# A change to a kernel

A Trainium2 kernel in Tile. Each change is traced through the code before it is run; then its result is given, and at the end why.

## The inputs

From the reference program:

~~~python
D_MODEL = 1024
BATCH = 1
SEQ = 256
DEPTH = 2
DEC_BATCH = 8
DEC_SEQ = 16
PAST_LEN = 512
CHUNK = 64
N_A_LAYERS = DEPTH // 2
N_B_LAYERS = DEPTH - N_A_LAYERS
SSM_EXPAND = 2
SSM_INNER = SSM_EXPAND * D_MODEL
SSM_HEAD_DIM = 64
SSM_HEADS = SSM_INNER // SSM_HEAD_DIM
SSM_STATE = 128
SSM_GROUPS = 8
SSM_HEADS_PER_GROUP = SSM_HEADS // SSM_GROUPS
CONV_WIDTH = 4
CONV_DIM = SSM_INNER + 2 * SSM_GROUPS * SSM_STATE
SSM_IN_DIM = SSM_INNER + CONV_DIM + SSM_HEADS
WINDOW = 128
WIN_CHUNKS = WINDOW // CHUNK
ATTN_HEADS = 16
KV_HEADS = 4
ATTN_HEAD_DIM = 64
Q_PER_KV = ATTN_HEADS // KV_HEADS
KV_DIM = KV_HEADS * ATTN_HEAD_DIM
PEER_HEADS = 8
PEER_NKEYS = 128
PEER_EXPERTS = PEER_NKEYS * PEER_NKEYS
PEER_QDIM = 256
PEER_HALF = PEER_QDIM // 2
PEER_TOPK = 16
PEER_TOKEN_BLOCK = 128
EPS = 1e-6
kernel_name = 'yoco_ssd_swa_sink_peer_stream_step'
~~~

The reference program's inputs, by name, type and shape:

~~~text
x_prompt: float32 [1, 256, 1024]
x_sample: float32 [8, 16, 1024]
state_ssm: float32 [1, 8, 32, 64, 128]
state_conv: float32 [1, 8, 3, 4096]
cache_k_win: float32 [8, 128, 4, 64]
cache_v_win: float32 [8, 128, 4, 64]
norm_mix: float32 [2, 1024]
norm_ffn: float32 [2, 1024]
norm_kv: float32 [1024]
norm_final: float32 [1024]
m_w_in: float32 [1, 1024, 6176]
m_conv_w: float32 [1, 4, 4096]
m_conv_b: float32 [1, 4096]
m_dt_bias: float32 [1, 32]
m_a_log: float32 [1, 32]
m_d_skip: float32 [1, 32]
m_norm: float32 [1, 2048]
m_w_out: float32 [1, 2048, 1024]
a_w_kv: float32 [1024, 512]
a_b_kv: float32 [512]
a_w_q: float32 [1, 1024, 1024]
a_b_q: float32 [1, 1024]
a_sinks: float32 [1, 16]
a_w_o: float32 [1, 1024, 1024]
a_b_o: float32 [1, 1024]
p_w_q: float32 [2, 1024, 2048]
p_sub_k1: float32 [2, 128, 128]
p_sub_k2: float32 [2, 128, 128]
p_u: float32 [2, 16384, 1024]
p_v: float32 [2, 16384, 1024]
~~~

## The kernel

This version passes the check below. Parts that the changes do not touch are left out, as marked.

~~~python
from contextlib import ExitStack, contextmanager
from itertools import chain
import concourse.bass as bass
import concourse.tile as tile
from concourse import mybir
from concourse.masks import make_identity
from concourse._compat import with_exitstack
F32 = mybir.dt.float32
F32R = mybir.dt.float32r
I32 = mybir.dt.int32
U32 = mybir.dt.uint32
BF16 = mybir.dt.bfloat16
AF = mybir.ActivationFunctionType
OP = mybir.AluOpType
AX = mybir.AxisListType
P = 128
D = 1024
KD = D // P
NB = 3
NP = 256
NT = NB * P
NSEQ = 8
TS = 16
EPS = 1e-6
INNER = 2048
HEADS = 32
GROUPS = 8
PH = 8
TOPK = 16
NKEY = 128
NEG = -1.0e30
LOWEST = -3.0e38
PADP = 3 + NP
SEG = 3 + TS
XPW = PADP + NSEQ * SEG
CVW = XPW - 3
ACT_W = 4
VLAG = 19
TAIL = 2
EARLY_W = (16, 24)
DONE = (2, 0, 1)
GLAG = 3
AHEAD = (0, 0)
DELAY = (2, 8)
EARLY = (4, 1)
RATES = (0.8, 1.15, 1.15, 1.15)
@with_exitstack
def encoder_step(ctx: ExitStack, tc: tile.TileContext, t_in, t_out):
    nc = tc.nc
    sync, act, dve, pool, pe = nc.sync, nc.scalar, nc.vector, nc.gpsimd, nc.tensor
    n_names = [0]
    def T(pl, shape, dt=F32, tag=None, bufs=None):
        n_names[0] += 1
        return pl.tile(shape, dt, tag=tag, name=f"{tag}_{n_names[0]}", **({} if bufs is None else {"bufs": bufs}))
    const = ctx.enter_context(tc.tile_pool(name="const", bufs=1))
    stream = ctx.enter_context(tc.tile_pool(name="stream", bufs=3))
    small = ctx.enter_context(tc.tile_pool(name="small", bufs=2))
    psum = ctx.enter_context(tc.tile_pool(name="psum", bufs=1, space=bass.MemoryType.PSUM))
    dram = ctx.enter_context(tc.tile_pool(name="dram", bufs=1, space=bass.MemoryType.DRAM))
    pin = tc.keep_in_program_order
    def bank(shape):
        return T(psum, shape, F32, tag="bank", bufs=8)
    def brow(src_ap, n, pl, tag):
        t = T(pl, [P, n], F32, tag=tag)
        sync.dma_start(t, bass.AP(tensor=src_ap.tensor, offset=src_ap.offset, ap=[[0, P], [1, n]]))
        return t
    ident = T(const, [P, P], F32, tag="ident")
    make_identity(nc, ident)
    iota = T(const, [P, P], F32, tag="iota")
    pool.iota(iota, pattern=[[1, P]], base=0, channel_multiplier=0, allow_small_or_imprecise_dtypes=True)
    mhalf = T(const, [P, NB], F32, tag="mhalf")
    pool.memset(mhalf, -0.5)
    gcol = T(const, [P, 5, KD], F32, tag="gcol")
    sync.dma_start(gcol, t_in["g_cols"])
    iob = T(const, [P, P, 4], BF16, tag="iob")
    dve.tensor_copy(iob, iota.unsqueeze(2).to_broadcast([P, P, 4]))
    same_q = T(const, [P, 8], F32, tag="same_q")
    same_t = T(const, [P, 16], F32, tag="same_t")
    dve.tensor_reduce(same_q, ident.rearrange("p (q i) -> p q i", i=16), axis=AX.X, op=OP.add)
    dve.tensor_reduce(same_t, ident.rearrange("p (q i) -> p i q", i=16), axis=AX.X, op=OP.add)
    def split(hi, lo, raw, scale=None):
        hi32 = hi.bitcast(F32)
        if scale is None:
            act.copy(hi, raw)
            dve.tensor_tensor(lo, raw, hi32, op=OP.subtract)
        else:
            act.activation(hi, raw, AF.Copy, scale=scale)
            dve.scalar_tensor_tensor(lo, raw, scale, hi32, op0=OP.mult, op1=OP.subtract)
        return hi, lo
    def load_raw(src, n=D):
        raw = T(stream, [P, n], F32, tag="raw")
        sync.dma_start(raw, src)
        return raw
    def load_split(src, n=D):
        return split_raw(load_raw(src, n), n)
    def split_raw(raw, n=D):
        hi = T(stream, [P, n], F32R, tag="hi", bufs=2)
        lo = T(stream, [P, n], F32R, tag="lo", bufs=2)
        return split(hi, lo, raw)
    def gemm_cols(ps, wt, xhi, xlo, c0, c1):
        whi, wlo = wt
        for k in range(KD):
            s = slice(k * P, (k + 1) * P)
            pe.matmul(ps, whi[:, s], xhi[:, k, c0:c1], start=(k == 0), stop=False)
            pe.matmul(ps, whi[:, s], xlo[:, k, c0:c1], start=False, stop=False)
            pe.matmul(ps, wlo[:, s], xhi[:, k, c0:c1], start=False, stop=(k == KD - 1))
    def gemm_rows(accs, terms, first, last):
        for b, halves in enumerate(accs):
            n = halves[0].shape[-1]
            for i, ((whi, wlo), xhi, xlo) in enumerate(terms):
                st, sp = first and i == 0, last and i == len(terms) - 1
                for x, w, s_, e_ in ((xhi(b), whi, st, False), (xhi(b), wlo, False, False), (xlo(b), whi, False, sp)):
                    for hf, ps in enumerate(halves):
                        mm = pe.matmul(ps, x, w[:, hf * n:(hf + 1) * n], start=s_, stop=e_)
                        if len(terms) > 1:
                            pin(mm)
    def gemm_row_loop(accs, terms):
        held, n = [], 0
        for term, more in terms:
            held.append(term)
            if more >= TAIL or more == 0:
                gemm_rows(accs, held, n == 0, more == 0)
                held, n = [], n + 1
    def rstd_of(h, junk, order=range(NB)):
        ss = T(small, [P, NB], F32, tag="ss")
        r = T(small, [P, NB], F32, tag="rstd")
        for b in order:
            c = slice(b, b + 1)
            sq = act.activation(junk(b), h[:, b], AF.Square, accum_out=ss[:, c])
            dve.tensor_scalar(ss[:, c], ss[:, c], 1.0 / D, EPS, op0=OP.mult, op1=OP.add)
            pool.tensor_tensor(r[:, c], ss[:, c], mhalf[:, c], op=OP.pow)
        after["act"] = sq
        return r
    after = {}
    @contextmanager
    def behind():
        with ExitStack() as c:
            for i in after.values():
                c.enter_context(tc.issue_after(i.ins))
            yield
    def normed_T(pls, xn, h, r, gis, use, order):
        outs = [(T(pl, [P, KD, NT], F32R, tag=f"xhi{i}"), T(pl, [P, KD, NT], F32R, tag=f"xlo{i}"))
                for i, pl in enumerate(pls)]
        for b in order:
            after["dve"] = dve.tensor_scalar(xn[:, b], h[:, b], r[:, b:b + 1], None, op0=OP.mult)
        for k in range(KD):
            ps = bank([P, NT])
            for b in order:
                pe.transpose(ps[:, b * P:(b + 1) * P], xn[:, b, k * P:(k + 1) * P], ident)
            for (hi, lo), gi in zip(outs, gis):
                split(hi[:, k], lo[:, k], ps, scale=gcol[:, gi, k:k + 1])
            use(k, outs)
        return outs
    hold = {}
    def open_h():
        hold["pool"] = tc.tile_pool(name="resid", bufs=1, side="right")
        hold["h"] = T(hold["pool"].__enter__(), [P, NB, D], F32, tag="h")
        return hold["h"]
    def close_h():
        hold.pop("pool").__exit__(None, None, None)
    def mamba(h_src):
        with ExitStack() as c:
            one = c.enter_context(tc.tile_pool(name="m1", bufs=1))
# ... lines 164 to 166 left out
            y_pool = c.enter_context(tc.tile_pool(name="my", bufs=1))
            xp_pool = c.enter_context(tc.tile_pool(name="mx", bufs=1))
            xhi = T(xp_pool, [P, KD, NT], F32R, tag="xhi")
            xlo = T(xp_pool, [P, KD, NT], F32R, tag="xlo")
            early = {ci: load_raw(t_in["w_in"][ci]) for ci in EARLY_W}
            wdt = T(one, [P, KD, HEADS], F32, tag="wdt")
            sync.dma_start(wdt, t_in["w_dt"])
            wdh = T(one, [P, KD, HEADS], F32R, tag="wdh")
            wdl = T(one, [P, KD, HEADS], F32R, tag="wdl")
            with tc.tile_pool(name="mxn", bufs=1) as xn_pool:
                xn = T(xn_pool, [P, NB, D], F32, tag="xn")
# ... lines 178 to 181 left out
                pr = bank([P, NT])
                for k in range(KD):
                    ps = bank([P, NT])
                    for b in range(NB):
                        pe.transpose(ps[:, b * P:(b + 1) * P], xn[:, b, k * P:(k + 1) * P], ident)
                    split(xhi[:, k], xlo[:, k], ps, scale=gcol[:, 0, k:k + 1])
                for k in range(KD):
                    pe.matmul(pr[:HEADS], wdh[:, k], xhi[:, k], start=(k == 0), stop=False)
                    pe.matmul(pr[:HEADS], wdl[:, k], xhi[:, k], start=False, stop=False)
                    pe.matmul(pr[:HEADS], wdh[:, k], xlo[:, k], start=False, stop=(k == KD - 1))
            two = c.enter_context(tc.tile_pool(name="m2", bufs=2))
            convw = T(one, [P, 32, 4], F32, tag="convw")
# ... lines 194 to 218 left out
            CMS = []
# ... lines 220 to 222 left out
            if True:
                def steps():
                    fi = T(one, [P, P], I32, tag="fi")
                    pool.iota(fi, pattern=[[1, 8], [0, 16]], base=0, channel_multiplier=0)
                    pi = T(one, [P, 1], I32, tag="pi")
                    pool.iota(pi, pattern=[[0, 1]], base=0, channel_multiplier=1)
                    ps4 = T(one, [P, 1], I32, tag="ps4")
                    dve.tensor_scalar(ps4, pi, 4, None, op0=OP.arith_shift_right)
# ... lines 231 to 234 left out
                    same = T(one, [P, P], F32, tag="same")
                    dve.tensor_scalar(same, fif, seqf, None, op0=OP.is_equal)
                    dve.tensor_scalar(seqm, iota[:, :NSEQ], seqf, None, op0=OP.is_equal)
                    ones = T(one, [P, P], F32, tag="ones")
                    pool.memset(ones, 1.0)
# ... lines 240 to 245 left out
                    for b in range(NB):
                        dve.tensor_scalar(msk[:, b], tri if b < 2 else tri_s, -NEG, NEG, op0=OP.mult, op1=OP.add)
                    tris, sames = (tri, tri, tri_s), (ones, ones, same)
                    raw = T(one, [HEADS, NT], F32, tag="dtraw")
                    act.copy(raw, pr[:HEADS])
                    pz = bank([P, NB, HEADS])
                    for b in range(NB):
                        pe.transpose(pz[:, b], raw[:, b * P:(b + 1) * P], ident[:HEADS, :HEADS])
                    zz, u, s, q, w = [T(one, [P, NB, HEADS], F32, tag=f"sp{i}") for i in range(5)]
                    dve.tensor_tensor(zz, pz, dtb[:, None, :].to_broadcast([P, NB, HEADS]), op=OP.add)
# ... lines 256 to 314 left out
                def heads(ap):
                    return ap.rearrange("p (r d) -> p r d", d=64)
                class Group:
                    def __init__(self, g):
                        self.g = g
                        self.hs = slice(4 * g, 4 * g + 4)
                    def fetch(self):
                        g = self.g
                        self.ab = T(two, [P, 4, NB, P], F32, tag="ab")
                        src = rows[4 * g:4 * g + 4]
                        sync.dma_start(self.ab, bass.AP(tensor=src.tensor, offset=src.offset,
                                                        ap=[[0, P], [1, 4 * NB * P]]))
                        self.s0 = T(two, [P, NSEQ, 256], F32, tag="s0")
                        sync.dma_start(self.s0, t_in["state_ssm"][g])
                        self.dg = T(two, [P, 2, P], F32, tag="dg", bufs=1)
                        for j in range(2):
                            pool.tensor_scalar(self.dg[:, j], ident, dsk[:, 2 * g + j:2 * g + j + 1], None, op0=OP.mult)
                    def b_tile(self):
                        self.BT = T(two, [P, NT], F32, tag="BT")
                        conv_tile(16 + self.g, self.BT)
                    def c_tile(self):
                        self.CT = T(two, [P, NT], F32, tag="CT")
                        conv_tile(24 + self.g, self.CT)
                        self.CM = CMS[self.g % 2]
                        src = self.CT[:, NP:].rearrange("p (s w t) -> p w s t", w=2, t=TS)
                        for w in range(2):
                            pool.tensor_copy(self.CM[:, w, :, w], src[:, w])
                    def x_tile(self, j):
                        if j == 0:
                            self.xs = T(two, [P, 2, NT], F32, tag="xs", bufs=1)
                        conv_tile(2 * self.g + j, self.xs[:, j])
# ... lines 346 to 381 left out
                    def tokens(self):
                        self.xdt = T(two, [P, NB, 256], F32, tag="xdt", bufs=1)
                        self.xde = T(two, [P, NB, 256], F32, tag="xde", bufs=1)
                        for b in range(NB):
                            px = bank([P, 256])
                            for j in range(2):
                                pe.transpose(px[:, j * P:(j + 1) * P], self.xs[:, j, b * P:(b + 1) * P], ident)
                            for o, sc in ((self.xdt, dt), (self.xde, ddt)):
                                dve.tensor_tensor(heads(o[:, b]), heads(px),
                                                  sc[:, b, self.hs].unsqueeze(2).to_broadcast([P, 4, 64]), op=OP.mult)
                    def states(self):
                        self.st = st = T(two, [P, 2, 256], F32, tag="st")
                        pst = bank([P, 2, 256])
                        for b in range(2):
                            pe.matmul(pst[:, b], self.Bt[:, b], self.xde[:, b], start=True, stop=True)
                        act.copy(st[:, 0], pst[:, 0])
                        dve.tensor_tensor(heads(st[:, 1]), heads(st[:, 0]),
                                          dec1[:, self.hs].unsqueeze(2).to_broadcast([P, 4, 64]), op=OP.mult)
                        dve.tensor_tensor(st[:, 1], st[:, 1], pst[:, 1], op=OP.add)
# ... lines 401 to 429 left out
                    def turn(self):
                        for j in range(2):
                            ct = 2 * self.g + j
                            pt = bank([P, NT])
                            for b in range(NB):
                                pe.transpose(pt[:, b * P:(b + 1) * P], self.y[:, b, j * P:(j + 1) * P], ident)
                            split(yhi[:, ct], ylo[:, ct], pt, scale=ng[:, ct:ct + 1])
                    def carry(self):
                        s0 = self.s0
                        dve.tensor_tensor(s0.rearrange("p s (r d) -> p s r d", d=64),
                                          s0.rearrange("p s (r d) -> p s r d", d=64),
                                          decS[:, :, self.hs].unsqueeze(3).to_broadcast([P, NSEQ, 4, 64]), op=OP.mult)
                        pss = [bank([P, 2, 256]) for _ in range(4)]
                        for i in range(NSEQ):
                            pe.matmul(pss[i // 2][:, i % 2], self.Bt[:, 2 + i], self.xde[:, 2], start=True, stop=True)
                        for k in range(4):
                            dve.tensor_tensor(s0[:, 2 * k:2 * k + 2], s0[:, 2 * k:2 * k + 2], pss[k], op=OP.add)
                    def store(self):
                        sync.dma_start(t_out["pr_ssm"][:, self.g * 256:(self.g + 1) * 256], self.st[:, 1])
                        sync.dma_start(t_out["sm_ssm"][self.g], self.s0)
                gs = []
                for g in range(GROUPS):
                    G_ = Group(g)
# ... lines 453 to 512 left out
    def attention():
        with ExitStack() as c:
            one = c.enter_context(tc.tile_pool(name="a1", bufs=1))
            two = c.enter_context(tc.tile_pool(name="a2", bufs=2))
# ... lines 517 to 551 left out
            xpool = c.enter_context(tc.tile_pool(name="ax", bufs=1))
            kctx = tc.tile_pool(name="akx", bufs=1)
# ... lines 554 to 557 left out
            def kv_block(k, outs):
                khi, klo = outs[0]
                with behind():
                    wt = load_split(t_in["w_kv"][k * P:(k + 1) * P, :], 512)
                gemm_rows(accs, [(wt, lambda b: khi[:, k, b * P:(b + 1) * P],
                                  lambda b: klo[:, k, b * P:(b + 1) * P])],
                          k == 0, k == KD - 1)
            (khi, klo), (qhi, qlo) = normed_T((kpool, xpool), xn, h, r, (4, 1), kv_block, DONE)
            kctx.__exit__(None, None, None)
            def q_tile(ct):
                ps = bank([P, NT])
                gemm_cols(ps, load_split(t_in["w_q"][ct]), qhi, qlo, 0, NT)
                act.activation(qT[:, ct], ps, AF.Identity, bias=bq[:, ct:ct + 1])
                n, g2 = divmod(ct, 2)
                for half in range(2):
                    dve.tensor_copy(qs[:, :, n, 2 * g2 + half],
                                    qT[64 * half:64 * half + 64, ct, NP:].rearrange("p (s t) -> p s t", t=TS))
# ... lines 575 to 578 left out
            for n in range(4):
                ps = bank([P, NT])
                for r2 in range(2):
                    for b in range(NB):
                        pe.matmul(ps[64 * r2:64 * r2 + 64, b * P:(b + 1) * P], kv[:, b, n * 64:(n + 1) * 64], ident,
                                  start=True, stop=True)
                act.copy(kT[:, n], ps)
            sync.dma_start(t_out["pr_k"], kv[:, 1, 0:256])
            sync.dma_start(t_out["pr_v"], kv[:, 1, 256:512])
# ... lines 588 to 591 left out
            def softmax(sm, sink, nsink, nh, nk):
# ... lines 593 to 599 left out
                for i in range(nh):
                    act.activation(sm[:, i], sm[:, i], AF.Exp, bias=nm[:, i:i + 1], scale=0.125,
                                   accum_out=den[:, i:i + 1])
                dve.tensor_tensor(den, den, es, op=OP.add)
# ... lines 604 to 606 left out
            P_, PT = {}, {}
            LAG = 4
            def scores(u):
                kind, i, n, par = u
                sm = T(two, [P, 512], F32, tag="sm", bufs=LAG + 2)
                if kind == "p":
                    nk = (P, NP)[i]
                    hf = slice(64 * par, 64 * par + 64)
                    ps = bank([P, 2, nk])
                    for j in range(2):
                        pe.matmul(ps[:, j], qT[hf, 2 * n + j, i * P:(i + 1) * P], kT[hf, n, 0:nk],
                                  start=True, stop=True)
                    sm = sm[:, :2 * nk].rearrange("p (n k) -> p n k", k=nk)
                    dve.tensor_tensor(sm, ps, (mask0, mask1)[i].unsqueeze(1).to_broadcast([P, 2, nk]), op=OP.add)
                    softmax(sm, snk[:, 4 * n + par:4 * n + 4:2], nsnk[:, 4 * n + par:4 * n + 4:2], 2, nk)
                else:
                    ps = bank([P, NP])
                    for h2 in range(2):
# ... lines 625 to 631 left out
            def transposes(u):
                sm = P_.pop(u)
                nh, nkb = sm.shape[1], sm.shape[2] // P
                pt = bank([P, nh, nkb, P])
                for j in range(nh):
                    for kb in range(nkb):
                        pe.transpose(pt[:, j, kb], sm[:, j, kb * P:(kb + 1) * P], ident)
                pT = T(two, [P, 512], F32, tag="pT", bufs=4)[:, :nh * nkb * P].rearrange(
                    "p (n k q) -> p n k q", k=nkb, q=P)
                act.copy(pT, pt)
                PT[u] = pT
            def values(u):
                kind, i, n, par = u
                if kind == "p":
                    if par == 0:
                        return
                    pT = (PT.pop((kind, i, n, 0)), PT.pop(u))
                    nkb = (1, 2)[i]
                    for j in range(2):
                        po = bank([P, P])
                        for h2 in range(2):
                            for kb in range(nkb):
                                pe.matmul(po[64 * h2:64 * h2 + 64, :], kv[:, kb, 256 + n * 64:256 + (n + 1) * 64],
                                          pT[h2][:, j, kb], start=(kb == 0), stop=(kb == nkb - 1))
                        act.copy(oT[:, 2 * n + j, i * P:(i + 1) * P], po)
                else:
                    pT = PT.pop(u)
                    po = bank([P, 2, 2, TS])
                    for h2 in range(2):
                        vs = slice((2 * n + h2) * 64, (2 * n + h2) * 64 + 64)
                        for g2 in range(2):
                            for kb in range(2):
                                v = cv[:, i, vs] if kb == 0 else kv[:, 2, 256 + vs.start:256 + vs.stop]
                                rhs = pT[:, 0, kb, 64 * h2:64 * h2 + 64].rearrange(
                                    "p (a b t) -> p b a t", b=2, t=TS)[:, g2]
                                pe.matmul(po[64 * g2:64 * g2 + 64, h2], v, rhs, start=(kb == 0), stop=(kb == 1))
                    act.copy(oT[:, 4 * n:4 * n + 4, NP + i * TS:NP + (i + 1) * TS], po.rearrange("p n a t -> p (n a) t"))
            todo = []
            for n in range(4):
# ... lines 671 to 688 left out
            with tc.tile_pool(name="a3", bufs=1) as late:
# ... lines 690 to 693 left out
                accs = [[bank([P, 512]) for _ in range(2)] for _ in range(NB)]
                gemm_row_loop(accs, (((load_split(t_in["w_o"][ct * P:(ct + 1) * P, :]),
                                       lambda b, ct=ct: ohi[:, ct, b * P:(b + 1) * P],
                                       lambda b, ct=ct: olo[:, ct, b * P:(b + 1) * P]), 7 - ct) for ct in range(8)))
                for b in range(NB):
                    for hf in range(2):
                        hh = h[:, b, hf * 512:(hf + 1) * 512]
                        dve.tensor_tensor(hh, hh, accs[b][hf], op=OP.add)
    def peer(l):
        with ExitStack() as c:
            one = c.enter_context(tc.tile_pool(name="p1", bufs=1))
            eidU = T(one, [P, 8, 16], I32, tag="eidU")
            e1T = T(one, [P, NP], BF16, tag="e1T")
            e2T = T(one, [P, NP], BF16, tag="e2T")
            e2n = T(one, [P, NP], F32, tag="e2n")
            g3 = T(one, [P, 3, NP], BF16, tag="g3")
            gT = T(one, [P, NT], F32, tag="gT")
            eidT = T(one, [P, P], I32, tag="eidT")
            HE = NKEY // 2
            gpools = [c.enter_context(tc.tile_pool(name="pg0", bufs=1))]
            G = [T(gpools[0], [P, HE, NP], F32, tag="G0"), None]
            qp = tc.tile_pool(name="pq", bufs=1)
            qpool = qp.__enter__()
            sk = T(qpool, [P, 2, P], F32, tag="sk")
            sync.dma_start(sk, t_in["sub_k"][l])
            qhi = T(qpool, [P, KD, NT], F32R, tag="qhi")
            qlo = T(qpool, [P, KD, NT], F32R, tag="qlo")
            qTp = T(qpool, [P, 2 * PH, NP], F32, tag="qTp")
            grow = brow(t_in["ffn_rows"][l], D, qpool, "grow")
            junk = T(one, [P, D], F32, tag="gath", bufs=3)
            h = hold["h"]
            rr = rstd_of(h, lambda b: junk)
            xn = []
            for b in range(NB):
                xn.append(qTp[:, 4 * b:4 * b + 4].rearrange("p c t -> p (c t)"))
                after["dve"] = dve.tensor_scalar(xn[b], h[:, b], rr[:, b:b + 1], None, op0=OP.mult)
            spill = T(dram, [P, NB, D], F32, tag=f"hd{l}")
            sync.dma_start(spill, h)
            close_h()
            xpool = tc.tile_pool(name="px", bufs=1, side="right")
            xp = xpool.__enter__()
            xhi = T(xp, [P, KD, NP], F32R, tag="xhi")
            xlo = T(xp, [P, KD, NP], F32R, tag="xlo")
            for k in range(KD):
                ps = bank([P, NT])
                for b in range(NB):
                    pe.transpose(ps[:, b * P:(b + 1) * P], xn[b][:, k * P:(k + 1) * P], ident)
                split(qhi[:, k], qlo[:, k], ps, scale=gcol[:, 2 + l, k:k + 1])
            act.copy(xhi, qhi[:, :, :NP])
            act.copy(xlo, qlo[:, :, :NP])
            dve.tensor_tensor(xn[2], xn[2], grow, op=OP.mult)
            xrow = T(dram, [8, 4, 4, D], F32, tag=f"xrow{l}")
            for c4 in range(4):
                sync.dma_start(xrow[:, c4], xn[2][32 * c4:32 * c4 + 32])
            VS, CI, IX, ES = {}, {}, {}, {}
            NCAND = 88
            io16 = T(qpool, [P, TOPK, TOPK], BF16, tag="io16")
            dve.tensor_copy(io16, iota[:, 0:TOPK].unsqueeze(2).to_broadcast([P, TOPK, TOPK]))
            def top16(vals, idx, src):
                tmp = T(qpool, list(src.shape), F32, tag=f"tk{src.shape[-1]}", bufs=2)
                dve.max(out=vals[:, 0:8], in_=src)
                dve.max_index(out=idx[:, 0:8], in_max=vals[:, 0:8], in_values=src)
                dve.match_replace(out=tmp, in_to_replace=vals[:, 0:8], in_values=src, imm_value=LOWEST)
                dve.max(out=vals[:, 8:16], in_=tmp)
                dve.max_index(out=idx[:, 8:16], in_max=vals[:, 8:16], in_values=tmp)
            def route(b, hd, q1, q2):
                if hd == 0:
                    VS[b] = T(qpool, [P, PH, TOPK], F32, tag="VS", bufs=2)
                    CI[b] = T(qpool, [P, PH, TOPK], U32, tag="CI", bufs=2)
                    IX[b] = T(qpool, [P, 2, PH, TOPK], U32, tag="IX", bufs=2)
                    ES[b] = T(qpool, [P, 2, PH, TOPK], F32, tag="ES", bufs=2)
                ps = bank([P, 2, P])
                pe.matmul(ps[:, 0], q1, sk[:, 0], start=True, stop=True)
                pe.matmul(ps[:, 1], q2, sk[:, 1], start=True, stop=True)
# ... lines 768 to 771 left out
                cand = T(qpool, [P, NCAND], F32, tag="cand", bufs=2)
                for c0, i0, i1, n in ((0, 0, 2, 16), (32, 2, 8, 8), (80, 8, 16, 1)):
                    m = i1 - i0
                    dve.tensor_tensor(cand[:, c0:c0 + m * n].rearrange("p (a b) -> p a b", b=n),
                                      v[:, 0, i0:i1].unsqueeze(2).to_broadcast([P, m, n]),
                                      v[:, 1, 0:n].unsqueeze(1).to_broadcast([P, m, n]), op=OP.add)
                top16(VS[b][:, hd], CI[b][:, hd], cand)
                yield
            def decode(b, hs):
                nh = hs.stop - hs.start
                sh = [P, nh, TOPK]
                p = CI[b][:, hs]
                t1 = T(qpool, sh, U32, tag="t1")
                dve.tensor_scalar(t1, p, 4, None, op0=OP.logical_shift_right)
                t2 = T(qpool, sh, U32, tag="t2")
                dve.tensor_scalar(t2, p, 3, None, op0=OP.logical_shift_right)
                i = T(qpool, sh, F32, tag="ri")
                dve.scalar_tensor_tensor(i, t2, -2.0, t1, op0=OP.add, op1=OP.max)
                dve.scalar_tensor_tensor(i, p, -72.0, i, op0=OP.add, op1=OP.max)
                m = T(qpool, sh, F32, tag="rm")
                dve.tensor_scalar(m, i, 8.0, 16.0, op0=OP.mult, op1=OP.add)
                dve.scalar_tensor_tensor(m, i, 16.0, m, op0=OP.mult, op1=OP.min)
                dve.scalar_tensor_tensor(m, i, 72.0, m, op0=OP.add, op1=OP.min)
                ij = T(qpool, [P, 2] + sh[1:], BF16, tag="ij")
                dve.tensor_copy(ij[:, 0], i)
                dve.tensor_tensor(ij[:, 1], p, m, op=OP.subtract)
                yield
                m2 = 2 * nh
                ix = T(qpool, [P, 2, nh * TOPK, 2], BF16, tag="ixb")
                dve.tensor_copy(ix, IX[b][:, :, hs].rearrange("p i h k -> p i (h k)").unsqueeze(3).to_broadcast(
                    [P, 2, nh * TOPK, 2]))
                oh = T(qpool, [P, m2, TOPK, TOPK], BF16, tag="oh")
                dve.tensor_tensor(oh, ij.rearrange("p i h k -> p (i h) k").unsqueeze(2).to_broadcast([P, m2, TOPK, TOPK]),
                                  io16.unsqueeze(1).to_broadcast([P, m2, TOPK, TOPK]), op=OP.is_equal)
                yield
                ohp = oh.rearrange("p a k (c z) -> p (a k) c z", z=2)
                dve.tensor_tensor(ohp, ohp, ix.rearrange("p i k z -> p (i k) z").unsqueeze(2).to_broadcast(
                    [P, m2 * TOPK, TOPK // 2, 2]), op=OP.mult)
                yield
                for n in (8, 4, 2):
                    dve.tensor_tensor(oh[:, :, 0:n], oh[:, :, 0:n], oh[:, :, n:2 * n], op=OP.add)
                for k in range(2):
                    o = oh[:, k * nh:(k + 1) * nh]
                    dve.tensor_tensor(ES[b][:, k, hs], o[:, :, 0], o[:, :, 1], op=OP.add)
                yield
            def group(tok, g):
                return tok.rearrange("p (c g r) -> p g c r", c=4, g=8)[:, g]
            def route_end(b):
                vs = VS[b]
                g = T(qpool, [P, PH, TOPK], F32, tag="gate", bufs=1)
                dve.tensor_tensor(g, vs, vs[:, :, 0:1].to_broadcast([P, PH, TOPK]), op=OP.subtract)
                act.activation(g, g, AF.Exp)
                den = T(qpool, [P, PH], F32, tag="gden", bufs=1)
                dve.tensor_reduce(den, g, axis=AX.X, op=OP.add)
                dve.reciprocal(den, den)
                dve.tensor_tensor(g, g, den.unsqueeze(2).to_broadcast([P, PH, TOPK]), op=OP.mult)
                es = [ES[b][:, 0], ES[b][:, 1]]
                if b == 2:
                    dve.tensor_scalar(es[0], es[0], float(NKEY), float(l * NKEY * NKEY), op0=OP.mult, op1=OP.add)
                    dve.tensor_tensor(es[0], es[0], es[1], op=OP.add)
                for _ in range(DELAY[b == 2]):
                    yield
                srcs = [(g, gT[:, b * P:(b + 1) * P])]
                srcs += ([(es[0], eidT)] if b == 2 else
                         [(es[0], e1T[:, b * P:(b + 1) * P]), (es[1], e2T[:, b * P:(b + 1) * P])])
                ps = bank([P, 3, P])
                for i, (s_, d_) in enumerate(srcs):
                    pin(pe.transpose(ps[:, i], s_.rearrange("p h k -> p (h k)"), ident))
                for i, (s_, d_) in enumerate(srcs):
                    dve.tensor_copy(d_, ps[:, i])
                if b == 2:
                    lay = T(one, [P, 8, P], F32, tag="gath", bufs=3)
                    for g_ in range(8):
                        dve.tensor_tensor(lay[:, g_].rearrange("p (q c r) -> p q c r", c=4, r=4),
                                          group(ps[:, 1], g_).unsqueeze(1).to_broadcast([P, 8, 4, 4]),
                                          same_q.unsqueeze(2).unsqueeze(3).to_broadcast([P, 8, 4, 4]), op=OP.mult)
                    for _ in range(DELAY[1]):
                        yield
                    pu = bank([P, 8, 16])
                    for g_ in range(8):
                        pin(pe.matmul(pu[:, g_], lay[:, g_], same_t, start=True, stop=True))
                    dve.tensor_copy(eidU, pu)
                yield
                if b < 2:
                    bs = slice(b * P, (b + 1) * P)
                    act.mul(e2n[:, bs], ps[:, 2], -1.0)
                    rest = gT[:, bs]
                    for i in range(3):
                        dve.tensor_copy(g3[:, i, bs], rest)
                        if i < 2:
                            dve.tensor_tensor(rest, rest, g3[:, i, bs], op=OP.subtract)
            def routing(b, query):
                for hd in range(PH):
                    while query(hd) is None:
                        yield
                    yield from route(b, hd, *query(hd))
                    if hd % 4 == 3:
                        yield from decode(b, slice(hd - 3, hd + 1))
                yield from route_end(b)
            def pull(gen, n, ahead=0):
                with tc.high_priority(offset=ahead):
                    for _ in range(n):
                        if next(gen, gen) is gen:
                            return False
                return True
            qs = []
            sample = routing(2, lambda hd: qs[2 * hd:2 * hd + 2] if len(qs) > 2 * hd + 1 else None)
            def prompt_query(b):
                return lambda hd: ([qTp[:, 2 * hd + i, b * P:(b + 1) * P] for i in range(2)]
                                   if len(qs) > 2 * hd + 1 else None)
            prompt = chain(routing(0, prompt_query(0)), routing(1, prompt_query(1)))
            for ct in range(2 * PH):
                ps = bank([P, NT])
                with behind():
                    wt = load_split(t_in["p_w_q"][l, ct])
                gemm_cols(ps, wt, qhi, qlo, 0, NT)
                qs.append(T(qpool, [P, P], F32, tag="qs", bufs=4))
                act.copy(qs[ct], ps[:, NP:])
                act.copy(qTp[:, ct], ps[:, :NP])
                pull(sample, 2, AHEAD[0])
                if ct >= EARLY[0]:
                    pull(prompt, EARLY[1])
            out_s = [bank([P, 512]) for _ in range(2)]
            items = []
            for k in range(P + VLAG):
                items += ([("u", k)] if k < P else []) + ([("v", k - VLAG)] if k >= VLAG else [])
            fetched, xg, au, coef, cm = {}, {}, {}, {}, {}
            def token(k):
                return k % 4, k // 4
            def load_group(g):
                xg[g] = T(one, [P, D], F32, tag="xg", bufs=2)
                rows = xrow[g]
                sync.dma_start(xg[g], bass.AP(tensor=rows.tensor, offset=rows.offset, ap=[[0, 8], [D, 16], [1, D]]))
            def fetch(i):
                if i >= len(items):
                    return
                kind, k = items[i]
                if kind == "u":
                    tab, idx = t_in["p_u"], eidU[:, k // 16, k % 16:k % 16 + 1]
                else:
                    q, r = token(k)
                    tab, idx = t_in["p_v"], eidT[:, 32 * q + r:32 * q + r + 1]
                fetched[i] = T(one, [P, D], F32, tag="gath", bufs=3)
                pool.indirect_dma_start(out=fetched[i], out_offset=None, in_=tab,
                                        in_offset=bass.IndirectOffsetOnAxis(ap=idx, axis=0))
            due = []
            def group_end(g, lay):
                ps = bank([P, 16])
                pin(pe.matmul(ps, lay.rearrange("p q i -> p (q i)"), same_t, start=True, stop=True))
                a = coef[g] = T(one, [P, 16], F32, tag="a", bufs=2)
                act.activation(a, ps, AF.Gelu_apprx_tanh)
                a4 = a.rearrange("p (c r) -> p c r", r=4)
                dve.tensor_tensor(a4, a4, group(gT[:, NP:], g), op=OP.mult)
            def sample_step(i):
                kind, k = items[i]
                if due and due[0][0] <= i:
                    group_end(*due.pop()[1:])
                tile_ = fetched.pop(i)
                g, j = divmod(k, 16)
                if kind == "u":
                    if j == 0:
                        au[g] = T(one, [P, 16], F32, tag="au", bufs=2)
                        if g + 1 < 8:
                            load_group(g + 1)
                    tc.keep_in_program_order(dve.scalar_tensor_tensor(
                        tile_, tile_, 1.0, xg[g], op0=OP.mult, op1=OP.mult, accum_out=au[g][:, j:j + 1]))
                    if j == 15:
                        xg.pop(g)
                        lay = T(one, [P, 8, 16], F32, tag="cm", bufs=2)
                        dve.tensor_tensor(lay, au.pop(g).unsqueeze(1).to_broadcast([P, 8, 16]),
                                          same_q.unsqueeze(2).to_broadcast([P, 8, 16]), op=OP.mult)
                        due.append((i + GLAG, g, lay))
                else:
                    q, r = token(k)
                    if q == 0:
                        cm[r] = T(one, [P, 4, 32], F32, tag="cm", bufs=2)
                        dve.scalar_tensor_tensor(cm[r], iota[:, None, 0:32].to_broadcast([P, 4, 32]), float(r),
                                                 coef[g][:, r % 4::4].unsqueeze(2).to_broadcast([P, 4, 32]),
                                                 op0=OP.is_equal, op1=OP.mult)
                    for hf in range(2):
                        pe.matmul(out_s[hf][32 * q:32 * q + 32, :], cm[r][:, q],
                                  tile_[:, hf * 512:hf * 512 + 512],
                                  start=(r == 0), stop=(r == 31), tile_position=(0, 32 * q))
            def u_step(e2):
                ps = bank([P, NP])
                gemm_cols(ps, load_split(t_in["u_t"][l, e2]), xhi, xlo, 0, NP)
                act.activation(G[e2 // HE][:, e2 % HE], ps, AF.Gelu_apprx_tanh)
            def w_step(hf, t0):
                ps = bank([P, 8, HE])
                for i0 in (0, 4):
                    ts = slice(t0 + i0, t0 + i0 + 4)
                    a = T(one, [P, P, 4], BF16, tag="oa", bufs=2)
                    if (t0 + i0) % 8 < ACT_W:
                        for i in range(4):
                            act.activation(a[:, :, i], iota, AF.Square, bias=e2n[:, t0 + i0 + i:t0 + i0 + i + 1])
                        act.activation(a, a, AF.Relu, scale=-1.0, bias=1.0)
                    else:
                        dve.tensor_tensor(a, iob, e2T[:, None, ts].to_broadcast([P, P, 4]), op=OP.is_equal)
                    e = T(one, [P, HE, 4], BF16, tag="ob", bufs=2)
                    dve.tensor_tensor(e, iob[:, hf * HE:(hf + 1) * HE],
                                      e1T[:, None, ts].to_broadcast([P, HE, 4]), op=OP.is_equal)
                    eg = T(one, [P, 3, HE, 4], BF16, tag="og", bufs=2)
                    dve.tensor_tensor(eg, e[:, None].to_broadcast([P, 3, HE, 4]),
                                      g3[:, :, None, ts].to_broadcast([P, 3, HE, 4]), op=OP.mult)
                    for i in range(4):
                        for j in range(3):
                            pe.matmul(ps[:, i0 + i], a[:, :, i], eg[:, j, :, i], start=(j == 0), stop=(j == 2))
                gv = G[hf][:, :, t0:t0 + 8]
                dve.tensor_tensor(gv, gv, ps.rearrange("p t e -> p e t"), op=OP.mult)
            accs, tail = [], []
            vtab = t_in["p_v"][l * NKEY * NKEY:(l + 1) * NKEY * NKEY].rearrange("(a b) d -> a b d", b=NKEY)
            def v_step(e2):
                if e2 == 0:
                    accs.extend([[bank([P, 512]) for _ in range(2)] for _ in range(2)])
                wt = load_split(vtab[e2])
                phi = T(vpool, [P, NP], F32R, tag="phi", bufs=2)
                plo = T(vpool, [P, NP], F32R, tag="plo", bufs=2)
                split(phi, plo, G[e2 // HE][:, e2 % HE])
                tail.append((wt, lambda b: phi[:, b * P:(b + 1) * P], lambda b: plo[:, b * P:(b + 1) * P]))
                if e2 <= NKEY - 1 - TAIL or e2 == NKEY - 1:
                    gemm_rows(accs, tail, e2 == 0, e2 == NKEY - 1)
                    tail.clear()
            done = [0.0, 0]
            def tick(rate):
                done[0] += rate
                while done[1] < min(int(done[0]), len(items)):
                    fetch(done[1] + 2)
                    sample_step(done[1])
                    done[1] += 1
            busy = True
            for e2 in range(HE):
                u_step(e2)
                if busy:
                    busy = pull(sample, 2, AHEAD[0])
                    if not busy:
                        load_group(0)
                        fetch(0)
                        fetch(1)
                else:
                    pull(prompt, 2 if e2 % 4 == 0 else 1, AHEAD[1])
                    tick(RATES[0])
            while pull(prompt, 1):
                pass
            qp.__exit__(None, None, None)
            gpools.append(c.enter_context(tc.tile_pool(name="pg1", bufs=1)))
            G[1] = T(gpools[1], [P, HE, NP], F32, tag="G1")
            for e2 in range(HE):
                u_step(HE + e2)
                tick(RATES[1])
                if e2 % 2 == 1:
                    w_step(0, 8 * (e2 // 2))
            xpool.__exit__(None, None, None)
            h = open_h()
            sync.dma_start(h, spill)
            vctx = tc.tile_pool(name="pv", bufs=1, side="right")
            vpool = vctx.__enter__()
            for e2 in range(HE):
                v_step(e2)
                tick(RATES[2])
                if e2 % 2 == 1:
                    w_step(1, 8 * (e2 // 2))
            for e2 in range(HE):
                v_step(HE + e2)
                tick(RATES[3])
            tick(len(items))
            for b in DONE:
                for hf in range(2):
                    hh = h[:, b, hf * 512:hf * 512 + 512]
                    dve.tensor_tensor(hh, hh, (accs[b] if b < 2 else out_s)[hf], op=OP.add)
            vctx.__exit__(None, None, None)
    def final():
        with tc.tile_pool(name="f1", bufs=1) as one:
            h = hold["h"]
            g = brow(t_in["norm_final"], D, one, "g")
            y = T(one, [P, NB, D], F32, tag="y")
            r = rstd_of(h, lambda b: y[:, b], DONE)
            for b in DONE:
                dve.scalar_tensor_tensor(y[:, b], h[:, b], r[:, b:b + 1], g, op0=OP.mult, op1=OP.mult)
                sync.dma_start(t_out["y"][b * P:(b + 1) * P, :], y[:, b])
        close_h()
# ... lines 1052 to 1056 left out
_OUTS = {
# ... lines 1058 to 1066 left out
def _layout(i):
# ... lines 1068 to 1070 left out
    def cols(w):
        n = w.shape[1] // P
        return w.reshape(KD, P, n, P).transpose(2, 1, 0, 3).reshape(n, P, KD * P)
    a = {}
    a["x"] = np.concatenate([f["x_prompt"][0], f["x_sample"].reshape(NSEQ * TS, D)], 0)
    g = np.stack([f["norm_mix"][0], f["norm_mix"][1], f["norm_ffn"][0], f["norm_ffn"][1], f["norm_kv"]])
    a["g_cols"] = g.reshape(5, KD, P).transpose(2, 0, 1)
    a["ffn_rows"] = f["norm_ffn"]
    a["norm_final"] = f["norm_final"]
    w = f["m_w_in"][0]
    a["w_in"] = cols(w[:, 16 * P:48 * P])
    a["w_z"] = w[:, :16 * P].reshape(2, 4, P, GROUPS, 256).transpose(3, 0, 2, 1, 4).reshape(GROUPS, 2, P, 1024)
    a["w_dt"] = w[:, 48 * P:].reshape(KD, P, HEADS).transpose(1, 0, 2)
    a["conv_w"] = f["m_conv_w"][0].reshape(4, 32, P).transpose(2, 1, 0)
    a["conv_b"] = f["m_conv_b"][0].reshape(32, P).T
# ... lines 1086 to 1104 left out
    a["sub_k"] = np.stack([f["p_sub_k1"], f["p_sub_k2"]], 1).transpose(0, 3, 1, 2)
    a["u_t"] = f["p_u"].reshape(2, NKEY, NKEY, KD, P).transpose(0, 1, 4, 3, 2).reshape(2, NKEY, P, KD * P)
    a["p_u"] = f["p_u"].reshape(2 * NKEY * NKEY, D)
    a["p_v"] = f["p_v"].reshape(2 * NKEY * NKEY, D)
    return {k: c(v) for k, v in a.items()}
def _unlayout(r):
    import numpy as np
    c = np.ascontiguousarray
    cv = r["convs"].transpose(2, 3, 1, 0).reshape(NSEQ + 1, 3, 4096)
    return (
        c(r["y"][:NP].reshape(1, NP, D)),
        c(r["y"][NP:].reshape(NSEQ, TS, D)),
# ... lines 1117 to 1125 left out
def kernel(**inputs):
# ... lines 1127 to 1129 left out
    from concourse.bass_utils import run_bass_kernel_spmd as _run
    nc = _bacc.Bacc("TRN2", target_bir_lowering=False, num_devices=1)
    arrays = _layout(inputs)
    t_in = {k: nc.dram_tensor(f"in_{k}", v.shape, _mybir.dt.from_np(v.dtype), kind="ExternalInput").ap()
            for k, v in arrays.items()}
    t_out = {k: nc.dram_tensor(f"out_{k}", s, F32, kind="ExternalOutput").ap() for k, s in _OUTS.items()}
    with _tile.TileContext(nc, schedule_with_timeline_sim=True) as tc:
        encoder_step(tc, t_in, t_out)
    r = _run(nc, [{f"in_{k}": v for k, v in arrays.items()}], core_ids=[0])
    return _unlayout({k: r.results[0][f"out_{k}"] for k in _OUTS})
~~~

## The check

Each version is built for the chip and then run in the instruction-level simulator with its race detector on. The run must end, and the outputs must be finite and agree with the reference within bounds. A version can fail by a data race, a semaphore race, a deadlock, NaN or inf, wrong values, a read of memory that it has not written, or a refusal by the build. The simulator fills memory that was never written with NaN and refuses most reads of bytes that still belong to an earlier tile. Tile gives a tile its slot at its first write; tiles of one tag take their slots in the order in which the code first writes them, while other ready work may be reordered; a deadlock over slots is found when the kernel is built.

## Change 1, to the kernel above

~~~diff
--- before.py
+++ after.py
@@ -37,7 +37,8 @@
 ACT_W = 4
 VLAG = 19
 TAIL = 2
-EARLY_W = (16, 24)
+OB = 1
+EARLY_W = (16,)
 DONE = (2, 0, 1)
 GLAG = 3
 AHEAD = (0, 0)
@@ -72,8 +73,8 @@
     pool.memset(mhalf, -0.5)
     gcol = T(const, [P, 5, KD], F32, tag="gcol")
     sync.dma_start(gcol, t_in["g_cols"])
-    iob = T(const, [P, P, 4], BF16, tag="iob")
-    dve.tensor_copy(iob, iota.unsqueeze(2).to_broadcast([P, P, 4]))
+    iob = T(const, [P, P, 8], BF16, tag="iob")
+    dve.tensor_copy(iob, iota.unsqueeze(2).to_broadcast([P, P, 8]))
     same_q = T(const, [P, 8], F32, tag="same_q")
     same_t = T(const, [P, 16], F32, tag="same_t")
     dve.tensor_reduce(same_q, ident.rearrange("p (q i) -> p q i", i=16), axis=AX.X, op=OP.add)
@@ -958,6 +959,13 @@
                 act.activation(G[e2 // HE][:, e2 % HE], ps, AF.Gelu_apprx_tanh)
             def w_step(hf, t0):
                 ps = bank([P, 8, HE])
+                ts = slice(t0, t0 + 8)
+                e = T(one, [P, HE, 8], BF16, tag="ob", bufs=OB)
+                dve.tensor_tensor(e, iob[:, hf * HE:(hf + 1) * HE],
+                                  e1T[:, None, ts].to_broadcast([P, HE, 8]), op=OP.is_equal)
+                eg = T(one, [P, 3, HE, 8], BF16, tag="og", bufs=OB)
+                dve.tensor_tensor(eg, e[:, None].to_broadcast([P, 3, HE, 8]),
+                                  g3[:, :, None, ts].to_broadcast([P, 3, HE, 8]), op=OP.mult)
                 for i0 in (0, 4):
                     ts = slice(t0 + i0, t0 + i0 + 4)
                     a = T(one, [P, P, 4], BF16, tag="oa", bufs=2)
@@ -966,16 +974,10 @@
                             act.activation(a[:, :, i], iota, AF.Square, bias=e2n[:, t0 + i0 + i:t0 + i0 + i + 1])
                         act.activation(a, a, AF.Relu, scale=-1.0, bias=1.0)
                     else:
-                        dve.tensor_tensor(a, iob, e2T[:, None, ts].to_broadcast([P, P, 4]), op=OP.is_equal)
-                    e = T(one, [P, HE, 4], BF16, tag="ob", bufs=2)
-                    dve.tensor_tensor(e, iob[:, hf * HE:(hf + 1) * HE],
-                                      e1T[:, None, ts].to_broadcast([P, HE, 4]), op=OP.is_equal)
-                    eg = T(one, [P, 3, HE, 4], BF16, tag="og", bufs=2)
-                    dve.tensor_tensor(eg, e[:, None].to_broadcast([P, 3, HE, 4]),
-                                      g3[:, :, None, ts].to_broadcast([P, 3, HE, 4]), op=OP.mult)
+                        dve.tensor_tensor(a, iob[:, :, 0:4], e2T[:, None, ts].to_broadcast([P, P, 4]), op=OP.is_equal)
                     for i in range(4):
                         for j in range(3):
-                            pe.matmul(ps[:, i0 + i], a[:, :, i], eg[:, j, :, i], start=(j == 0), stop=(j == 2))
+                            pe.matmul(ps[:, i0 + i], a[:, :, i], eg[:, j, :, i0 + i], start=(j == 0), stop=(j == 2))
                 gv = G[hf][:, :, t0:t0 + 8]
                 dve.tensor_tensor(gv, gv, ps.rearrange("p t e -> p e t"), op=OP.mult)
             accs, tail = [], []
~~~

### Trace

1. The hunks, in order.
- Constants: `OB = 1` is new; `EARLY_W` goes from `(16, 24)` to `(16,)`, so `early` in `mamba` takes one `raw` tile of the `stream` pool instead of two.
- `iob` in `const` grows from `[P, P, 4]` to `[P, P, 8]` bf16, and its fill broadcasts to 8.
- `w_step`, head: `e` (tag `ob`, `[P, 64, 8]`) and `eg` (tag `og`, `[P, 3, 64, 8]`) move out of the `i0` loop, cover 8 tokens, and take `bufs=OB`.
- `w_step`, loop: the VectorE form of `a` reads `iob[:, :, 0:4]`; the per-half `e` and `eg` are removed; the matmul reads `eg[:, j, :, i0 + i]`.

2. `EARLY_W`. The line `early = {ci: load_raw(t_in["w_in"][ci]) for ci in EARLY_W}` now issues one DMA, for tile 16. The callers are `conv_tile(16 + self.g, self.BT)`, `conv_tile(24 + self.g, self.CT)` and `conv_tile(2 * self.g + j, ...)`. Over g = 0..7 they ask for 16..23, 24..31 and 0..15. The dictionary never held more than two of these 32, so `conv_tile` is already called with 30 indices absent from `early`; tile 24 becomes the 31st. The body of `conv_tile`, which consumes `early`, is left out.

3. Slots of `raw`. The `stream` pool has `bufs=3`. Could the shorter prefetch cause a slot deadlock? Before, two slots were held from the head of `mamba` until the consumers ran, and any other `load_raw` in between had one slot. Now one is held and two are free. Fewer held slots cannot add a wait on a slot.

4. `iob`, writer and readers. `dve.tensor_copy(iob, iota.unsqueeze(2).to_broadcast([P, P, 8]))` writes all 128 × 8 elements per partition, with `iob[p, x, z] = x`. The values 0..127 are exact in bf16. The printed readers are two, both in `w_step`. `iob[:, hf * HE:(hf + 1) * HE]` has shape `[P, 64, 8]`, rows 0..63 for hf = 0 and 64..127 for hf = 1, matching `e`. `iob[:, :, 0:4]` has shape `[P, 128, 4]`, matching `a`. That operand now has a middle step of 8 elements with inner runs of 4, all inside the row of 1024 elements, and dim 0 remains the partition. The Trainium skill, "SBUF — State Buffer", states that later dims are element steps along the partition, which is what is meant here. A reader of `iob` in the omitted lines is not printed; the printed ones were both updated.

5. Space. `iob` goes from 128 × 4 × 2 = 1024 to 2048 bytes per partition, 1024 more for the whole kernel. Tag `ob`: before 64 × 4 × 2 = 512 bytes × 2 slots = 1024; now 64 × 8 × 2 = 1024 × 1 slot = 1024. Tag `og`: before 3 × 64 × 4 × 2 = 1536 × 2 = 3072; now 3072 × 1 = 3072. Pool `p1` is unchanged. Is `peer`, with two 64 KiB `G` tiles, within 1 KiB of the limit? A sum for its phases, in bytes per partition:
- `const`: 512 + 512 + 12 + 160 + 2048 + 32 + 64 = 3340.
- `stream`: `raw` 3 × 4096, `hi` 2 × 4096, `lo` 2 × 4096 = 28672, if no omitted call asks for more than n = 1024.
- `small`: printed tags under 100.
- `p1`: `eidU` 512, `e1T` 512, `e2T` 512, `e2n` 1024, `g3` 1536, `gT` 1536, `eidT` 512, `gath` 12288, `xg` 8192, `a` 128, `au` 128, `cm` 1024, `oa` 2048, `ob` 1024, `og` 3072 = 34048.
- Second phase: `G0` + `G1` 131072, `px` 16384; total about 213600, which is 208.6 KiB.

6. That total exceeds the rough 208 KiB (212992 bytes) that the Trainium skill, "SBUF — State Buffer", gives as usable, so it needs resolving in bytes. Exact: 3340 + 28672 + 48 + 34048 + 131072 + 16384 = 213564. The passing version has 1024 less, 212540, which is 452 under 212992. The third phase swaps `px` for `h` 12288 plus `phi` and `plo` 2 × 2 × 1024 = 4096, again 16384, the same total. The first phase: `G0` 65536, `px` 16384, and `pq` with `sk` 1024, `qhi` and `qlo` 24576, `qTp` 16384, `grow` 4096, `io16` 512, `oh` 4096, `qs` 2048, `VS`/`CI`/`IX`/`ES` 6144, and roughly 4500 more in small tags, about 63400; total about 211400, below the limit.

7. So the printed lines put the old kernel 452 bytes under 208 KiB before padding, and the new one 572 bytes over. Does any hunk give space back? `EARLY_W` changes no allocation, since `raw` keeps 3 slots. `OB = 1` only holds `ob` and `og` level. Against this stands the uncertainty of the limit: the skill gives it as approximate, 224 KiB less a 16 KiB scratch. Padding and omitted tags in `small` only raise both totals. With padding of each small tile to 32 bytes, `mhalf` adds 20, and `ss` and `rstd` take 128 instead of 48, adding 80: old 212640, new 213664. The old total fits 212992 with 352 to spare; the new one is 672 over. The closeness of the passing total to exactly 208 KiB supports that figure as the real bound.

8. Single slots in `w_step`. Call n writes `e`, then `eg` reads it, then 24 matmuls read `eg`. Call n + 1 writes `e` after call n's `eg` op, and writes `eg` after call n's last matmul. Those matmuls need `a` (2 slots, one per `i0`) and a bank, both written earlier in code order than call n + 1's `eg`. No cycle forms; Tile orders the reuse through the tile release.

9. Indices. t0 runs 0, 8, ..., 248; `ts` reaches 248..255 of NP = 256. `e` and `eg` use `ts = slice(t0, t0 + 8)` before the loop rebinds it. For t0 = 128, i0 = 4, i = 3, `a[:, :, 3]` is token 135 and `eg[:, j, :, 7]` is token 135, written to `ps[:, 7]`. With `ACT_W = 4`, i0 = 0 takes ScalarE and i0 = 4 takes VectorE. `e1T` and `g3` are complete after `while pull(prompt, 1)`. Each group runs start to stop in code order over its own 64 columns; 8 × 64 fp32 fills one bank.

10. Operands. `eg` has three free dims, `[3, 64, 8]`, as the broadcasts do; all SBUF inputs start at partition 0. The moving operand has a step of 8 bf16 elements, 64 long, last index 2 × 512 + 63 × 8 + 7 = 1535 of 1536. These are in bounds.

11. Weighing. The arithmetic, indices and slot reuse close. One fault remains: the extra 1024 bytes of `iob` live through the phases where `G0`, `G1` and 16384 bytes on the right side coexist, and the sum passes 212992 by about 670 bytes. It would be met at build time on every schedule, ahead of any run. It rests on the limit being 208 KiB; if the limit is somewhat higher, the version should pass. The forecast is a refusal for lack of SBUF space.

Verdict before the run: the build refuses it (chance of passing: 36 in 100).

### Result

The version was refused by the build.

~~~text
ValueError: Not enough space for pool "pg1" with 64 kb per partition, max_allocated=0 in MemoryType.SB. There was 63.0625 kb per partition left
  Pool allocated at kernel.py:1018
  line 1139, in kernel: encoder_step(tc, t_in, t_out)
~~~

## Trying a fix

Steps 5 to 7 found it: `iob` at 8 wide adds 1024 bytes per partition. `pg1` asks for 64 kb and finds 63.0625, 960 bytes short. A repair must return at least 960; a 4-wide `iob`, repeated by a broadcast in `e`, returns 1024.

~~~diff
--- before.py
+++ after.py
@@ -74,6 +74,6 @@
     gcol = T(const, [P, 5, KD], F32, tag="gcol")
     sync.dma_start(gcol, t_in["g_cols"])
-    iob = T(const, [P, P, 8], BF16, tag="iob")
-    dve.tensor_copy(iob, iota.unsqueeze(2).to_broadcast([P, P, 8]))
+    iob = T(const, [P, P, 4], BF16, tag="iob")
+    dve.tensor_copy(iob, iota.unsqueeze(2).to_broadcast([P, P, 4]))
     same_q = T(const, [P, 8], F32, tag="same_q")
     same_t = T(const, [P, 16], F32, tag="same_t")
@@ -962,6 +962,8 @@
                 ts = slice(t0, t0 + 8)
                 e = T(one, [P, HE, 8], BF16, tag="ob", bufs=OB)
-                dve.tensor_tensor(e, iob[:, hf * HE:(hf + 1) * HE],
-                                  e1T[:, None, ts].to_broadcast([P, HE, 8]), op=OP.is_equal)
+                dve.tensor_tensor(e.rearrange("p x (a b) -> p x a b", b=4),
+                                  iob[:, hf * HE:(hf + 1) * HE].unsqueeze(2).to_broadcast([P, HE, 2, 4]),
+                                  e1T[:, ts].rearrange("p (a b) -> p a b", b=4).unsqueeze(1).to_broadcast(
+                                      [P, HE, 2, 4]), op=OP.is_equal)
                 eg = T(one, [P, 3, HE, 8], BF16, tag="og", bufs=OB)
                 dve.tensor_tensor(eg, e[:, None].to_broadcast([P, 3, HE, 8]),
~~~

The 1024 bytes returned cover the missing 960 and leave 64, as `ob` and `og` keep their totals. One instruction still fills all 8 tokens of `e`; its operands are `[P, 64, 2, 4]`, three free dims, a count already used for `lay`. `iob[:, :, 0:4]` is now the whole tile. The remaining risks are the single slots of `ob` and `og` and the left-out use of `early`; both look small. Chance of passing: 88 in 100.

The patched version passed the check.

The patched version passed: the 1024 bytes returned are enough, and the single slots of `ob` and `og` and the shorter `EARLY_W` stand together in the simulator; it was not run on a chip, and no hunk was tested alone. The patch cures the fault for the check. It gives up only the 8-wide `iob`; `e` and `eg` still cover 8 tokens, and no order is added. The printed code shows no other place to mend.

## Why change 1 failed

The rule comes from the message: a pool is refused when it needs more than the SBUF space left per partition as it opens. At that point `const`, `stream`, `small`, `p1`, `pg0` and `px` are still open. The same pool opens in the original kernel, where the smaller `iob` protected it: by subtraction 65600 bytes were left, a margin of 64.

On a chip. The build refuses this version, so no program exists and nothing reaches a chip.

The trace in hindsight. Steps 5 to 7 decided it: the byte sum for the phase with `G0`, `G1` and `px` recounts correctly (213564, padded 213664) and isolates the growth of `iob`. The margins were off. Step 7 says "352 to spare" and "672 over", step 11 "about 670 bytes"; the true overrun is 288 bytes larger, and the spare before the change smaller by as much. That gap lies in left-out allocations, padding or the limit, and the message does not say which. Step 7 rested on a guess that the skill's approximate 208 KiB is exact; the refusal answers step 11's doubt for this version without giving the limit itself. Step 2 rested on the left-out `conv_tile`, step 5 on left-out tags. The pass of the patched version bears out steps 8 to 10 on the single slots and the 8-token indices.

To carry over. When a change enlarges a tile, add up in bytes every pool open at the point where that tile's pool is entered and at each point where another pool is entered while that tile's pool is open, since a passing kernel may have only tens of bytes to spare there. A trade of `bufs` against tile size that only holds one tag level does not offset growth in another.
